# A change to a kernel

A Trainium2 kernel in raw Bass. Each change is traced through the code before it is run; then its result is given, and at the end why.

## The inputs

From the reference program:

~~~python
D_MODEL = 1024
BATCH = 1
SEQ = 256
DEPTH = 1
N_META = 16
D_MIX = D_MODEL
D_HYENA = D_MIX // 2
D_HGRN = D_MIX - D_HYENA
HYENA_ORDER = 2
SHORT_CONV = 3
FILTER_EMB = 33
FILTER_BANDS = (FILTER_EMB - 1) // 2
FILTER_HIDDEN = 64
DECAY_TARGET = 1e-2
FAST_DECAY_PCT = 0.3
SLOW_DECAY_PCT = 1.5
HGRN_HEAD_DIM = 128
HGRN_HEADS = D_HGRN // HGRN_HEAD_DIM
CHUNK = 64
N_GROUPS = 8
EXPERTS_PER_GROUP = 8
N_EXPERTS = N_GROUPS * EXPERTS_PER_GROUP
TOP_K = 2
D_EXPERT = D_MODEL // 2
MOE_BLOCK = 128
D_HYENA_PROJ = (HYENA_ORDER + 1) * D_HYENA
D_HGRN_PROJ = 5 * D_HGRN
D_IN_PROJ = D_HYENA_PROJ + D_HGRN_PROJ
EPS = 1e-6
DEPTH_2 = 2
N_MEM = 256
N_BRANCH = 5
BRANCH_WIDTH = D_MODEL // 2
N_HEADS = 4
HEAD_DIM = BRANCH_WIDTH // N_HEADS
SB_BLOCK = 128
GMLP_BLOCK = 128
GM_GROUPS = 4
CONV_WIDTH = 4
ROPE_BASE = 10000.0
_first_inputs = second_inputs
_narrow_inputs = second_inputs
_drawn_inputs = setup_inputs
def setup_inputs(seed=0):
    out = dict(first_inputs(seed))
    for name, value in second_inputs(seed + 1).items():
        if name != "x":
            out[name + "_2"] = value
    return out
def setup_inputs(seed=0):
    import zlib
    import numpy as np
    out = dict(_drawn_inputs(seed))
    spreads = {}
    factors = {'lb_bwd': 4.615,
     'b_fgate_2': 26.088,
     'hgrn_norm': 3.975,
     'filt_freq': 3.375,
     'hyena_norm': 2.772,
     'norm_ffn': 3.011}
    for name, (base, spread) in spreads.items():
        noise = np.random.default_rng([zlib.crc32(name.encode()), seed]).standard_normal(out[name].shape)
        drawn = base * np.exp(spread * noise) if base else spread * noise
        out[name] = jnp.asarray(drawn.astype(out[name].dtype))
    for name, factor in factors.items():
        out[name] = (out[name] * factor).astype(out[name].dtype)
    return out
~~~

## The kernel

This version passes the check below. Parts that the changes do not touch are left out, as marked.

~~~python
import math
from contextlib import ExitStack
import numpy as np
import concourse.bass as bass
from concourse import mybir
F32 = mybir.dt.float32
I32 = mybir.dt.int32
ALU = mybir.AluOpType
ACT = mybir.ActivationFunctionType
AX = mybir.AxisListType.X
P = 128
D = 1024
KD = D // P
SEQ = 256
META = 16
T = META + SEQ
HALF = D // 2
HY = 3 * HALF // P
# ... lines 19 to 24 left out
NF = T
TW = [P, P, T - 2 * P]
NE, NG, EPG = 64, 8, 8
# ... lines 28 to 31 left out
LAYERS = 2
NH, HD = 4, 128
# ... lines 34 to 49 left out
LEAD, WOVEN, STRIPS = 8, 24, 32
# ... lines 51 to 54 left out
HEAD_SUMS = ((3, 0), (3, 1), (2, 1), (6, 0))
# ... lines 56 to 62 left out
SHARED_W = 28300
class Pack:
    def __init__(self):
        self.parts, self.at, self.n = [], {}, 0
# ... lines 67 to 70 left out
        self.at[name] = (self.n, a.shape[1])
# ... lines 72 to 79 left out
def shape_constants():
# ... lines 81 to 95 left out
    half = HD // 2
# ... lines 97 to 116 left out
    for at, kt, qs in ((0, 0, np.arange(SEQ)), (SEQ, 1, np.arange(P, SEQ))):
# ... lines 118 to 172 left out
class Chain:
    def __init__(self, eng, sem):
        self.eng, self.sem, self.base, self.n = eng, sem, 0, 0
# ... lines 176 to 178 left out
    def link(self, ins):
        self.tick(ins)
        self.eng.wait_ge(self.sem, self.base + self.n)
    def turn(self, i, per, start):
        self.base, self.n = start + i * per, 0
    def end_turn(self, per):
        assert self.n == per, (self.sem, self.n)
class Layout:
    def __init__(self, arena, at=0):
        self.arena, self.at = arena, at
    def take(self, *dims):
        n = int(np.prod(dims))
        v = self.arena[:, self.at:self.at + n]
        self.at += n
        if len(dims) == 2:
            v = v.rearrange("p (a b) -> p a b", b=dims[1])
        elif len(dims) == 3:
            v = v.rearrange("p (a b c) -> p a b c", b=dims[1], c=dims[2])
        return v
def norm_squares(act, src, squares, done):
    act.activation(squares, src, ACT.Square).then_inc(done, 1)
def norm_sum(pe, ones, squares, n, out, done):
    for k in range(n):
        last = pe.matmul(out, ones, squares[:, k, :], start=(k == 0), stop=(k == n - 1))
    last.then_inc(done, 1)
def norm_rstd(act, chain, out, total, width, eps, done):
    chain.link(act.activation(out, total, ACT.Ln, bias=eps, scale=1.0 / width))
    act.activation(out, out, ACT.Exp, scale=-0.5).then_inc(done, 1)
def build_program(nc, d, spot):
    with ExitStack() as ctx:
        named = {}
        def sem(name):
            if name not in named:
                named[name] = nc.alloc_semaphore(name)
            return named[name]
        ring = ctx.enter_context(nc.sbuf_tensor("ring", [P, RING, WSLOT], F32))
        arena = ctx.enter_context(nc.sbuf_tensor("arena", [P, SHARED_W], F32))
        rounds = ctx.enter_context(nc.sbuf_tensor("rounds", [P, 2], I32))
        pos_i = ctx.enter_context(nc.sbuf_tensor("pos_i", [P, SEQ], I32))
        ps = ctx.enter_context(nc.psum_tensor("ps", [P, 8, 512], F32))
# ... lines 219 to 225 left out
        rstd = lay.take(T)
# ... lines 227 to 229 left out
        free_at = lay.at
# ... lines 231 to 233 left out
        def P1(name, i=None, rows=P):
            at, w = spot["first"][name]
            return param1[0:rows, at:at + w] if i is None else param1[0:rows, at + i:at + i + 1]
        ident, ones, eps = C("ident"), C("ones"), C("eps")
# ... lines 238 to 240 left out
        conv = m1.take(HY, T)
# ... lines 242 to 249 left out
        def xr(v):
            return v.rearrange("p a b -> p (a b)")
# ... lines 252 to 298 left out
        ly.at = kept_at
        rt_q, rt_k, rt_v = ly.take(4, SEQ), ly.take(4, SEQ), ly.take(2, HALF)
        ly.at = kept_at + 2 * KD * SEQ
        hn_mem = ly.take(SEQ)
# ... lines 303 to 309 left out
        mem_t0 = kept.take(KD, SEQ)
# ... lines 311 to 359 left out
        def P2(l, name, i=0, rows=P, row=0):
            at, w = spot["layer"][name]
            return param2[row:row + rows, l * w_param2 + at + i:l * w_param2 + at + i + 1]
# ... lines 363 to 380 left out
        def layer_unit(sp, u):
            width = 3072 if any(plan.merge_unit <= u < plan.out_unit for plan in plans) else WSLOT
            sp.dma_start(unit_slot(u)[:, 0:width], d["w_layers"][u, :, 0:width]).then_inc(w3_in[u % RING2], 16)
        def layers_sync(sp):
# ... lines 385 to 388 left out
            for k in range(0, KD, 2):
                sp.wait_ge(sem("x_out"), (LAYERS - 1) * KD + k + 2)
                sp.dma_start(out[:, k:k + 2, :], x_tok[:, k:k + 2, :]).then_inc(sem("out"), 16)
            sp.wait_ge(sem("out"), 16 * KD // 2)
        def layers_pe(pe):
            for plan in plans:
# ... lines 395 to 470 left out
                for hd in range(NH):
# ... lines 472 to 475 left out
                    bank = ps[:, 4 + hd % 2, :]
                    pe.matmul(bank[:, 0:3 * P], C("notbefore"), sb_sp, start=True, stop=False, skip_group_check=True)
                    pe.matmul(bank[:, P:SEQ], ones, sb_sp[:, SEQ:3 * P], start=False, stop=True, skip_group_check=True).then_inc(sem("sr_ps"), 1)
# ... lines 479 to 549 left out
                for hd in range(NH):
# ... lines 551 to 557 left out
                    causal_sum(ps[:, 4 + hd % 2, SEQ:2 * SEQ], lambda kt: ones, ml_w[:, hd % 2, :]).then_inc(sem("mo_ps"), 1)
# ... lines 559 to 570 left out
                for i, src in enumerate((rt_q, rt_q, rt_k, rt_k)):
                    pe.matmul(ps[:, 2 + i, :], C("rot"), xr(src[:, 2 * (i % 2):2 * (i % 2) + 2, :]), start=True, stop=True).then_inc(sem("rr_ps"), 1)
# ... lines 573 to 626 left out
                pe.matmul(ps[:, 2, 0:SEQ], ones, post_sq[:, 0, :], start=True, stop=True).then_inc(sem("ss_post"), 1)
        def layers_act(act):
# ... lines 629 to 631 left out
            for plan in plans:
# ... lines 633 to 635 left out
                def take(name, i, dst, scale=None):
                    j = job(name, i)
                    job_done(act, j)
                    src = ps[:, j % 2, :] if name in ON_TOKENS else ps[:, j % 2, 0:SEQ]
                    if name == "sb_v":
                        scale = pre_col[:, i:i + 1]
                    ins = act.copy(dst, src) if scale is None else act.mul(dst, src, scale)
                    ins.then_inc(sem(f"job_out{j % 2}"), 1)
                def exp_neg(name, i):
                    j = job(name, i)
                    job_done(act, j)
                    act.activation(esig[:, j % 2, :], ps[:, j % 2, 0:SEQ], ACT.Exp, scale=-1.0).then_inc(sem("jexp"), 1)
                if l == 0:
                    for k in range(KD):
                        act.activation(an[:, k, :], x_tok[:, k, :], ACT.Square, scale=P1("norm_final", k)).then_inc(sem("sq_pre"), 1)
                        act.activation(post_sq[:, k, :], x_tok[:, k, :], ACT.Square).then_inc(sem("sq_last"), 1)
                else:
                    for k in range(KD):
                        act.wait_ge(sem("x_out"), (l - 1) * KD + k + 1)
                        act.mul(x_gain[:, k, :], x_tok[:, k, :], P2(l, "norm_pre", k)).then_inc(sem("x_gain"), 1)
                        act.activation(an[:, k, :], x_tok[:, k, :], ACT.Square).then_inc(sem("sq_pre"), 1)
                for dst, name in ((w_if, "w_if"), (gm_ws, "gm_ws")):
                    act.dma_start(xr(dst), d[name][l]).then_inc(sem("in_layer"), 16)
                act.dma_start(xr(gm_rows), d["gm_rows"][l].partition_broadcast(P)).then_inc(sem("in_rows"), 16)
                if l == 0:
                    act.dma_start(late, d["late"]).then_inc(sem("in_late"), 16)
                    act.dma_start(xr(mem_raw), d["mem"]).then_inc(sem("in_mem_again"), 16)
                w("ss_pre", 1, 1)
                norm_rstd(act, lc, rstd[:, 0:SEQ], ps[:, 3, 0:SEQ], D, eps if l else C("eps_squared"), sem("pre_r"))
                if l == 0:
                    norm_rstd(act, lc, esig[:, 0, :], ps[:, 3, SEQ:2 * SEQ], D, eps, sem("final_r"))
                w("col_ps", 1, 1)
                act.copy(pre_col, ps[:, 2, 0:2]).then_inc(sem("pre_col"), 1)
# ... lines 669 to 681 left out
                act.activation(gm_mv[:, :, 1], gm_mv[:, :, 1], ACT.Exp, scale=-0.5).then_inc(sem("gm_r"), 1)
                for i in range(4):
                    take("sb_k", i, sb_k[:, i, :])
                def sb_softplus(hd):
                    w("sz_ps", NH, hd + 1)
                    act.copy(sb_z[:, hd % 2, :], ps[:, 2 + hd % 2, 0:3 * P]).then_inc(sem("sb_zc"), 1)
# ... lines 688 to 692 left out
                    act.activation(sb_sp, sb_sp, ACT.Ln, bias=ones[:, 0:1]).then_inc(sem("sb_ln"), 1)
# ... lines 694 to 697 left out
                for hd in range(NH):
# ... lines 699 to 702 left out
                    act.activation(sb_w, sb_w, ACT.Exp).then_inc(sem("sb_e"), 1)
# ... lines 704 to 718 left out
                for hd in range(NH):
                    take("ml_q", hd, wide[:, hd, 3:3 + SEQ])
                    w("xt_ps", NH, hd + 1)
                    act.copy(xr(xa_t[:, hd % 2]), ps[:, 4 + hd % 2, :]).then_inc(sem("xa_t"), 1)
# ... lines 723 to 726 left out
                act.activation(wide_flat, ml_qk, ACT.Exp, scale=-1.0).then_inc(sem("ml_qke"), 1)
# ... lines 728 to 730 left out
                act.activation(wide_flat, wide_flat, ACT.Exp, scale=-1.0).then_inc(sem("ml_qks"), 1)
# ... lines 732 to 734 left out
                act.activation(ml_g[0:4, 2, :], ml_g[0:4, 2, :], ACT.Ln, bias=ones[0:4, 0:1]).then_inc(sem("mg_l"), 1)
                take("ml_v", 1, ml_v[:, 1, :])
                for i in range(4):
                    j = job("ml_o", i)
                    job_done(act, j)
                    act.activation(ml_o[:, i, :], ps[:, j % 2, 0:SEQ], ACT.Exp, scale=-1.0).then_inc(sem(f"job_out{j % 2}"), 1)
                w("mg_r", 2, 2)
                act.activation(ml_rows[0:4, SEQ:2 * SEQ], ml_rows[0:4, SEQ:2 * SEQ], ACT.Exp).then_inc(sem("mg_e"), 1)
                w("mc_ps", 1, 1)
                act.copy(ml_col, ps[:, 3, 0:8]).then_inc(sem("ml_col"), 1)
                def ml_decays(hd):
                    w("ml_dx", 2 * NH, 2 * hd + 2)
                    act.activation(ml_w[:, hd % 2, :], ml_w[:, hd % 2, :], ACT.Exp).then_inc(sem("ml_de"), 1)
                    if hd >= 2:
                        w("ml_h", NH, hd - 1)
                    act.copy(ml_exm[:, hd % 2, :], ps[:, 2 + 4 * (hd % 2), SEQ:2 * SEQ]).then_inc(sem("ml_exm"), 1)
# ... lines 751 to 754 left out
                for hd in range(NH):
# ... lines 756 to 760 left out
                    act.activation(hn_sq[:, hd, :], ml_q[:, hd, :], ACT.Square).then_inc(sem("mlh_sq"), 1)
                def head_rstd(tag, at):
                    w(f"{tag}_var", 1, 1)
                    link(act.activation(xr(hn_r), ps[:, at:at + 2, :].rearrange("p a b -> p (a b)"), ACT.Ln, bias=eps))
                    act.activation(xr(hn_r), xr(hn_r), ACT.Exp, scale=-0.5).then_inc(sem(f"{tag}_r"), 1)
# ... lines 766 to 771 left out
                act.activation(xr(gm_u), xr(gm_u), ACT.Gelu_apprx_tanh).then_inc(sem("gm_gelu"), 1)
                act.preload_act_table_set(LN_EXP)
                for hd in range(NH):
# ... lines 775 to 777 left out
                    act.activation(hn_sq[:, hd, :], rt_q[:, hd, :], ACT.Square).then_inc(sem("rth_sq"), 1)
                for p in range(PAIRS):
# ... lines 780 to 786 left out
                    act.activation(esig[:, p % 2, :], ps[:, j % 2, 0:SEQ], ACT.Exp, scale=-1.0).then_inc(sem(f"job_out{j % 2}"), 1)
                    if p == 1:
                        head_rstd("rth", 2)
                for i in range(KD):
                    j = plan.out_at + i
                    job_done(act, j)
                    act.activation(post_sq[:, i, :], ps[:, j % 2, 0:SEQ], ACT.Square).then_inc(sem("post_sq"), 1)
                    act.copy(post[:, i, :], ps[:, j % 2, 0:SEQ]).then_inc(sem(f"job_out{j % 2}"), 1)
                w("ss_post", 1, 1)
                norm_rstd(act, lc, rstd[:, 0:SEQ], ps[:, 2, 0:SEQ], D, eps, sem("post_r"))
        def layers_dve(dve):
# ... lines 798 to 800 left out
            for plan in plans:
# ... lines 802 to 816 left out
                if l == 0:
                    for k in range(KD):
                        dve.tensor_scalar(x_gain[:, k, :], x_tok[:, k, :], P1("norm_final", k), P2(l, "norm_pre", k), ALU.mult, ALU.mult).then_inc(sem("x_gain"), 1)
# ... lines 820 to 831 left out
                if l == 0:
                    dve.scalar_tensor_tensor(an[:, 0, :], post_sq[:, 0, :], EPS, an[:, 0, :], ALU.mult, ALU.add).then_inc(sem("pre_sum"), 1)
                w("pre_r", 1, 1)
                for k in range(KD):
                    dve.tensor_tensor(an[:, k, :], x_gain[:, k, :], rstd[:, 0:SEQ], ALU.mult).then_inc(sem("pre_n"), 1)
                link(dve.tensor_scalar(keyneg, C("keymask"), BIG, -BIG, ALU.mult, ALU.add))
                if l:
                    dve.wait_ge(sem("in_mem_again"), 16)
                    for k in range(KD):
                        dve.scalar_tensor_tensor(mem_t[:, k, :], mem_raw[:, k, :], P2(l, "mem_norm", k), hn_mem, ALU.mult, ALU.mult).then_inc(sem("mem_n"), 1)
                else:
                    dve.wait_ge(sem("final_r"), 1)
                    for k in range(KD):
                        dve.scalar_tensor_tensor(x_tok[:, k, :], x_tok[:, k, :], P1("norm_final", k), esig[:, 0, :], ALU.mult, ALU.mult).then_inc(sem("x_kept"), 1)
# ... lines 846 to 938 left out
                dve.tensor_scalar(g1, ps[FG:FG + 4, 2, 0:SEQ], P2(l, "b_f", rows=4, row=FG), None, ALU.add).then_inc(sem("mg_x"), 1)
# ... lines 940 to 973 left out
                def head_scale(src, tag, y, done):
                    w(f"{tag}_r", 1, 1)
                    link(dve.tensor_tensor(xr(src), xr(src), xr(hn_r), ALU.mult))
                    dve.tensor_tensor(xr(y), xr(y), xr(src), ALU.mult).then_inc(sem(done), 1)
# ... lines 978 to 1004 left out
                for p in range(PAIRS):
# ... lines 1006 to 1020 left out
                    if p == 1:
# ... lines 1022 to 1025 left out
                        dve.tensor_tensor(xr(y_all[:, 2]), xr(y_all[:, 2]), xr(gm_u), ALU.mult).then_inc(sem("gm_y"), 1)
# ... lines 1027 to 1034 left out
                for k in range(0, KD, 2):
                    tick(dve.scalar_tensor_tensor(post[:, k, :], post[:, k, :], P2(l, "norm_post", k), rstd[:, 0:SEQ], ALU.mult, ALU.mult))
                    link(dve.scalar_tensor_tensor(post[:, k + 1, :], post[:, k + 1, :], P2(l, "norm_post", k + 1), rstd[:, 0:SEQ], ALU.mult, ALU.mult))
                    for i in (k, k + 1):
                        dve.tensor_tensor(x_tok[:, i, :], x_tok[:, i, :], post[:, i, :], ALU.add).then_inc(sem("x_out"), 1)
                w("x_out", KD, KD)
        spectra = m1.take(3, 4, HALF)
        assert m1.at <= SHARED_W, m1.at
        m4 = Layout(filt.rearrange("p a b c -> p (a b c)"))
        zt = m4.take(3, HALF)
        yf = m4.take(3, 2, HALF)
        prod = m4.take(2, HALF)
        assert m4.at <= 3 * 4 * HALF
        m5 = Layout(ring[:, RING - 3, :])
# ... lines 1049 to 1053 left out
        assert m5.at <= WSLOT
        vt = [m1.take(HALF) for _ in range(NCH - 1)] + [m4.take(HALF)]
        assert m1.at <= SHARED_W and m4.at <= 3 * 4 * HALF
        head_sq, hyena_sq = (spectra[:, i, 0:2, :].rearrange("p a b -> p (a b)").rearrange("p (a b) -> p a b", b=SEQ) for i in range(2))
        def strip_of(n):
            return 4 * UNIT_ORDER[n // 4] + n % 4
        def late_evacuated(eng, n):
            eng.wait_ge(sem("late_out"), n - WOVEN + 1 if n < WOVEN + 4 else 4 + 2 * (n - WOVEN - 3))
        e1 = Layout(arena, free_at)
        xn = e1.take(2, D)
        logits = e1.take(2, NG + NE)
        pick = e1.take(2, NE)
        slot_of = e1.take(2, NE)
        chosen = e1.take(2, NE)
        small = e1.take(24, 16)
        onehot = e1.take(2, P)
        weighted = e1.take(2, P)
        xg = e1.take(KD, P)
        back = e1.take(SEQ)
        gate_e = e1.take(FE)
# ... lines 1074 to 1085 stand in the diff
        block = block_one.enter_context(nc.Block())
        def job_evacuated(eng, j):
            eng.wait_ge(sem(f"strip_out{j % 2}"), j // 2 + 1)
        def strip_at(j):
            return ps[:, j % 2, 0:T]
        @block.sync
        def _(sp):
            sp.dma_start(xr(h), d["h"]).then_inc(sem("in_h"), 16)
            sp.dma_start(const, d["const"]).then_inc(sem("in_const"), 16)
            sp.dma_start(param1, d["param1"]).then_inc(sem("in_param1"), 16)
            sp.dma_start(feat[0:33, 0:T], d["features"][0:33, 0:T]).then_inc(sem("in_feat"), 16)
            sp.dma_start(fw1[0:33, :], d["filt_w1"]).then_inc(sem("in_feat"), 16)
            sp.dma_start(fw2[0:64, :], d["filt_w2"]).then_inc(sem("in_feat"), 16)
            for u, unit in enumerate(UNIT_ORDER):
                if u >= 3:
                    sp.wait_ge(sem("strip"), 4 * (u - 2))
                sp.dma_start(ring[:, SLOT1[u % 3], :], d["w_first"][unit]).then_inc(sem(f"w1_in{u % 3}"), 16)
                if u == 0:
                    sp.dma_start(fw3[0:64, :, :], d["filt_w3"].rearrange("k (a b) -> k a b", b=HALF)).then_inc(sem("in_w3"), 16)
                    sp.dma_start(xr(window), d["features"][:, T:T + 3 * HALF]).then_inc(sem("in_w3"), 16)
                if u == 1:
                    sp.dma_start(pos_i[:, :], d["positions"].partition_broadcast(P)).then_inc(sem("in_pos"), 16)
                    for l in range(LAYERS):
                        sp.dma_start(param2[:, l * w_param2:(l + 1) * w_param2], d["param2"][l]).then_inc(sem("in_param2"), 16)
                    sp.dma_start(four.rearrange("p a b c -> p (a b c)"), d["fourier"]).then_inc(sem("in_four"), 16)
            def expert_unit(v, g, free):
                s = (v + 2) % RING
                sp.wait_ge(sem("unit_free"), free + v + 1)
                src = d["w_experts"][bass.ds(g * 12 + v, 1), :, :].rearrange("a p n -> (a p) n")
# ... lines 1115 to 1120 stand in the diff
                expert_unit(v, 0, 0)
            sp.wait_ge(sem("rounds"), 1)
            n_rounds = sp.value_load(rounds[0:1, 0:1], min_val=1, max_val=SEQ // CAP)
            with sp.Fori(1, n_rounds * NGRP) as it:
                g = sp.snap(it % NGRP)
                for v in range(12):
                    expert_unit(v, g, it * 12)
            for u in range(RING2):
                sp.wait_ge(sem("unit_free"), n_rounds * (NGRP * 12) + (SLOT2[u] - 2) % RING + 1)
                layer_unit(sp, u)
        @block.tensor
        def _(pe):
# ... lines 1133 to 1136 left out
            def strip(n):
                w = weights(n)
                if n < WOVEN:
                    if n >= 2:
                        job_evacuated(pe, n - 2)
                    out = strip_at(n)
                else:
                    if n > WOVEN:
# ... lines 1145 to 1151 left out
            norm_sum(pe, ones, a, KD, ps[:, 3, 0:T], sem("ss_mix"))
# ... lines 1153 to 1163 left out
            for tt in range(3):
# ... lines 1165 to 1187 left out
            def conv_stage(n):
# ... lines 1189 to 1197 left out
                elif k < 4:
                    ft = k - 1
                    pe.wait_ge(sem("zt"), 3 * (o + 1))
                    if 3 * o + ft >= 1:
                        pe.wait_ge(sem("yf"), 3 * o + ft)
# ... lines 1203 to 1207 left out
                else:
                    c = k - 4
                    pe.wait_ge(sem("yf"), 3 * (o + 1))
# ... lines 1211 to 1230 left out
            def head_sum(hd):
                bank, half = HEAD_SUMS[hd]
                pe.wait_ge(sem("sq_head"), hd + 1)
                pe.matmul(ps[:, bank, half * SEQ:(half + 1) * SEQ], ones, head_sq[:, hd, :], start=True, stop=True).then_inc(sem("ss_head"), 1)
            def between(it, i):
                kind, n = BETWEEN[2 * it + i]
                if kind == "conv":
# ... lines 1238 to 1242 left out
            def mixed(k):
                return conv[:, k, META:T] if k < 4 else hg[:, k - 4, META:T]
            for it in range(2 * NH):
# ... lines 1246 to 1254 left out
                for c in range(NCH):
                    last = pe.matmul(ps[0:CHH, 6, c * CHH:(c + 1) * CHH], f_kk[:, b, c * CHH:(c + 1) * CHH],
                                     f_q[:, b, c * CHH:(c + 1) * CHH], start=(c == 0), stop=(c == NCH - 1), skip_group_check=True)
                last.then_inc(sem("scores_ps"), 1)
                for i in range(NCH - 1):
                    c = i + bwd
                    last = pe.transpose(ps[0:CHH, 7, i * P:(i + 1) * P], f_kk[:, b, c * CHH:(c + 1) * CHH], ident)
# ... lines 1262 to 1264 left out
                if it >= 1:
                    pe.wait_ge(sem("state"), it)
                for i in range(NCH - 1):
                    c = i + bwd
                    last = pe.matmul(ps[:, 0, i * P:(i + 1) * P], kd_t[0:CHH, i, :], vt[c][0:CHH, hd * P:(hd + 1) * P],
                                     start=(i == 0), stop=(i == NCH - 2), skip_group_check=True)
                last.then_inc(sem("state_ps"), 1)
                between(it, 1)
                if it == 2 * NH - 1:
# ... lines 1274 to 1279 stand in the diff
                    pe.wait_ge(sem("head"), hd)
                for c in range(NCH):
                    last = pe.matmul(ps[:, out, c * CHH:(c + 1) * CHH], vt[c][0:CHH, hd * P:(hd + 1) * P],
                                     sc_m[0:CHH, b, c * CHH:(c + 1) * CHH], start=(c == 0 and not bwd), stop=False, skip_group_check=True)
                    if c != (NCH - 1 if bwd else 0):
                        i = c if bwd else c - 1
                        last = pe.matmul(ps[:, out, c * CHH:(c + 1) * CHH], states[:, b, i * P:(i + 1) * P],
                                         f_q[:, b, c * CHH:(c + 1) * CHH], start=False, stop=False, skip_group_check=True)
                last.then_inc(sem("scan_ps"), 1)
# ... lines 1289 to 1293 left out
            pe.wait_ge(sem("mixed_hy"), 4)
            pe.wait_ge(sem("mixed_hg"), NH - 1)
            for n in range(4):
                for k in range(KD - 1):
                    pe.matmul(ps[:, 4 + n // 2, n % 2 * SEQ:(n % 2 + 1) * SEQ], w_out[n][:, k, :], mixed(k),
                              start=(k == 0 and n % 2 == 0), stop=False, skip_group_check=True)
                if n == 0:
                    head_sum(NH - 1)
            pe.wait_ge(sem("mixed_hg"), NH)
            pe.sem_inc(sem("unit_free"), 4)
# ... lines 1304 to 1335 stand in the diff
            pe.matmul(ps[:, 7, 2 * NE:3 * NE], ones, chosen[:, 0, :], start=True, stop=False)
            pe.matmul(ps[:, 7, 2 * NE:3 * NE], ones, chosen[:, 1, :], start=False, stop=True).then_inc(sem("slots_ps"), 1)
            def expert_group(it, mem_job=None):
                pe.wait_ge(sem("onehot"), it + 1)
                for k in range(KD):
                    for tt in range(2):
                        last = pe.matmul(ps[:, 4 + k // 4, (k % 4) * P:(k % 4 + 1) * P], xn[:, tt, k * P:(k + 1) * P],
                                         onehot[:, tt, :], start=(tt == 0), stop=(tt == 1))
                last.then_inc(sem("gather_ps"), 1)
                for tt in range(2):
                    last = pe.transpose(ps[:, 7, tt * P:(tt + 1) * P], weighted[:, tt, :], ident)
                last.then_inc(sem("back_ps"), 1)
                pe.wait_ge(sem("xg"), 2 * it + 2)
                for v in range(8):
# ... lines 1350 to 1356 left out
                    last.then_inc(sem("unit_free"), 1)
                    if v == 3 and mem_job is not None:
                        pe.wait_ge(sem("in_mem_w"), 32)
                        pe.wait_ge(sem("mem_t0"), KD)
                        t = mem_w[mem_job // NH].rearrange("p (s k m) -> p s k m", s=4, k=KD)
                        for k in range(KD):
                            if mem_job < NH:
                                last = pe.matmul(ps[:, 6, 0:SEQ], t[:, mem_job, k, :], mem_t0[:, k, :], start=(k == 0), stop=(k == KD - 1))
                            else:
                                m = mem_job - NH
                                last = pe.matmul(ps[:, 6, :], mem_t0[:, k, m * P:(m + 1) * P], t[:, :, k, :], start=(k == 0), stop=(k == KD - 1))
# ... lines 1368 to 1371 left out
                for c in range(FE // P):
                    last = pe.transpose(ps[:, 6, c * P:(c + 1) * P], mid[:, c * P:(c + 1) * P], ident)
                last.then_inc(sem("mid_ps"), 1)
                pe.wait_ge(sem("mid_t"), it + 1)
                for v in range(8, 12):
                    s = (v + 2) % RING
                    pe.wait_ge(sem(f"w2_in{s}"), it * 32 + (v // RING + 1) * 16)
                    w = ring[:, s, :].rearrange("p (e n) -> p e n", n=D)
# ... lines 1380 to 1383 left out
                    last.then_inc(sem("unit_free"), 1)
# ... lines 1385 to 1396 left out
        def _(act):
            ac = Chain(act, sem("act_chain"))
            act.preload_act_table_set(LN_EXP)
            act.wait_ge(sem("in_h"), 16)
            norm_squares(act, xr(h), xr(a), sem("sq_mix"))
            act.wait_ge(sem("in_const"), 16)
            act.wait_ge(sem("ss_mix"), 1)
            norm_rstd(act, ac, rstd, ps[:, 3, 0:T], D, eps, sem("rstd_mix"))
            act.wait_ge(sem("hid_arg"), 1)
            act.activation(hid[0:64, :], hid[0:64, :], ACT.Sin).then_inc(sem("hid_act"), 1)
            def log_forget(it):
                hd, bwd, b = it // 2, it % 2, it % 2
                act.activation(f_rel[:, b, :], hg[:, 4 + 4 * bwd + hd, :], ACT.Ln, bias=lb[:, bwd, 0, hd:hd + 1],
                               scale=lb[:, bwd, 1, hd:hd + 1]).then_inc(sem("log_f"), 1)
            def scan_exp(it):
                b = it % 2
                act.wait_ge(sem("cum"), it + 1)
                act.activation(f_q[:, b, :], f_rel[:, b, :], ACT.Exp).then_inc(sem("scan_exp"), 1)
                act.activation(f_kk[:, b, :], f_rel[:, b, :], ACT.Exp, scale=-1.0).then_inc(sem("scan_exp"), 1)
                act.activation(decay[:, b, :], decay[:, b, :], ACT.Exp).then_inc(sem("scan_exp"), 1)
            for n in range(WOVEN + 1):
# ... lines 1418 to 1421 left out
                if n == 20:
                    act.wait_ge(sem("strip_out0"), 7)
# ... lines 1424 to 1426 left out
                if n == LEAD:
                    for i in range(12):
                        o, part, ft = i // 6, i // 3 % 2, i % 3
                        act.wait_ge(sem("spectrum_ps"), i + 1)
                        act.copy(spectra[0:TW[ft], ft, 2 * o + part, :], ps[0:TW[ft], 4 + i % 4, :]).then_inc(sem("spectrum"), 1)
                    act.wait_ge(sem("rope_arg"), 1)
                    act.activation(xr(rope), xr(rope), ACT.Sin).then_inc(sem("rope"), 1)
                    act.preload_act_table_set(LN_EXP)
                    act.wait_ge(sem("lb_diff"), 1)
                    act.activation(lb[:, :, 0, :], lb[:, :, 0, :], ACT.Exp).then_inc(sem("lb_exp"), 1)
                act.wait_ge(sem("strip"), n + 1)
                if n == WOVEN:
                    act.wait_ge(sem("convolved"), 5)
                    act.copy(padded[:, j % 4, 1:T + 1], ps[:, 3, 0:T]).then_inc(sem("late_out"), 1)
                elif j < HY:
# ... lines 1442 to 1445 left out
                    act.copy(padded[:, j % 4, 1:T + 1], strip_at(n)).then_inc(sem(f"strip_out{n % 2}"), 1)
                elif 24 <= j < 28:
                    act.copy(hg[:, j - HY, :], strip_at(n)).then_inc(sem(f"strip_out{n % 2}"), 1)
                else:
                    act.activation(sig[:, n % 2, :], strip_at(n), ACT.Exp, scale=-1.0).then_inc(sem("strip_exp"), 1)
            for c in range(NCH):
                act.wait_ge(sem("vt_ps"), c + 1)
                act.copy(vt[c][0:CHH, :], ps[0:CHH, 6 + c % 2, :]).then_inc(sem("vt"), 1)
            def head_squares(hd):
                act.wait_ge(sem("head"), hd + 1)
                act.activation(head_sq[:, hd, :], hg[:, 4 + hd, META:T], ACT.Square).then_inc(sem("sq_head"), 1)
            def head_rstd(hd):
                act.wait_ge(sem("ss_head"), hd + 1)
                bank, half = HEAD_SUMS[hd]
                norm_rstd(act, ac, head_sq[:, hd, :], ps[:, bank, half * SEQ:(half + 1) * SEQ], P, eps, sem("rstd_head"))
            def between(it, i):
# ... lines 1462 to 1466 left out
                if j < HY:
                    act.wait_ge(sem("convolved"), j - 3)
                    act.copy(padded[:, j % 4, 1:T + 1], ps[:, 3, 0:T]).then_inc(sem("late_out"), 1)
                else:
# ... lines 1471 to 1473 left out
                    act.activation(sig[:, c % 2, :], ps[:, 3, 0:T], ACT.Exp, scale=-1.0).then_inc(sem("late_out"), 1)
                    act.copy(hg[:, 16 + c, :], ps[:, 3, 0:T]).then_inc(sem("late_out"), 1)
            act.wait_ge(sem("strip_out0"), WOVEN // 2)
            act.wait_ge(sem("strip_out1"), WOVEN // 2)
            for it in range(2 * NH):
                if it < 2 * NH - 1:
                    log_forget(it + 1)
                act.wait_ge(sem("keys_ps"), it + 1)
                if it >= 1:
                    act.wait_ge(sem("state_ps"), it)
                act.copy(xr(kd_t[0:CHH]), ps[0:CHH, 7, 0:(NCH - 1) * P]).then_inc(sem("keys_t"), 1)
                between(it, 0)
                if it < 2 * NH - 1:
# ... lines 1487 to 1492 stand in the diff
                    head_rstd(1)
                    act.wait_ge(sem("z"), 12)
                    act.activation(hyena_sq, conv[:, 0:4, META:T], ACT.Square).then_inc(sem("sq_hy"), 1)
                between(it, 1)
            act.wait_ge(sem("ss_head"), 3)
            act.wait_ge(sem("ss_hy"), 1)
            norm_rstd(act, ac, rstd[:, 0:SEQ], ps[:, 2, 0:SEQ], HALF, eps, sem("rstd_hy"))
            head_rstd(2)
            head_squares(NH - 1)
# ... lines 1502 to 1524 stand in the diff
                act.wait_ge(sem("unit_free"), it * 12 + 6 + 4)
                act.activation(gate_e, ps[:, 0, :], ACT.Exp, scale=-1.0).then_inc(sem("gate_exp"), 1)
                if mem_job is not None:
                    act.wait_ge(sem("mem_ps"), mem_job + 1)
                    if mem_job < NH:
                        act.copy(mem_k0[:, mem_job, :], ps[:, 6, 0:SEQ]).then_inc(sem("mem_kv"), 1)
                    else:
                        act.copy(mem_v0[:, mem_job - NH, :], ps[:, 6, :]).then_inc(sem("mem_kv"), 1)
                act.wait_ge(sem("mid_ps"), it + 1)
                act.copy(xr(mid_t), ps[:, 6, :]).then_inc(sem("mid_t"), 1)
# ... lines 1535 to 1541 left out
        def _(dve):
# ... lines 1543 to 1546 left out
            def short_conv(j):
                if j < LEAD:
                    job_evacuated(dve, j)
                else:
                    late_evacuated(dve, WOVEN + j - LEAD)
                src = padded[:, j % 4, :]
                y = conv[:, j, :]
                link(dve.tensor_scalar(y, src[:, 0:T], P1("conv_w", j), P1("conv_b", j), ALU.mult, ALU.add))
                link(dve.scalar_tensor_tensor(y, src[:, 1:T + 1], P1("conv_w", HY + j), y, ALU.mult, ALU.add))
                dve.scalar_tensor_tensor(y, src[:, 2:T + 2], P1("conv_w", 2 * HY + j), y, ALU.mult, ALU.add).then_inc(sem("convolved"), 1)
# ... lines 1557 to 1562 left out
            for k in range(KD):
                dve.scalar_tensor_tensor(a[:, k, :], h[:, k, :], P1("norm_mix", k), rstd, ALU.mult, ALU.mult).then_inc(sem("normed_mix"), 1)
            for i in range(2):
                dve.wait_ge(sem("hid"), i + 1)
                ph, wr = hid[0:64, :], wrap[0:64, :]
                link(dve.tensor_scalar(ph, ps[0:64, 2, 0:T], P1(f"filt_b{i + 1}", rows=64), P1("filt_freq", rows=64), ALU.add, ALU.mult))
# ... lines 1569 to 1577 left out
            for tt in range(3):
                for c in range(4):
                    dve.wait_ge(sem("filt_ps"), n + 1)
                    dve.tensor_tensor(filt[0:TW[tt], tt, c, :], ps[0:TW[tt], 4 + n % 4, :], window[0:TW[tt], tt, :], ALU.mult).then_inc(sem("filt"), 1)
# ... lines 1582 to 1615 left out
            def conv_stage(n):
                o, k = n // 8, n % 8
                if k == 0:
                    for tt in range(3):
                        dve.wait_ge(sem("zt_ps"), 3 * o + tt + 1)
                        dve.tensor_copy(zt[0:TW[tt], tt, :], ps[0:TW[tt], TURN_BANK[tt], :]).then_inc(sem("zt"), 1)
                elif k < 4:
# ... lines 1623 to 1638 left out
                    dve.tensor_tensor(ys, ys, t2, ALU.add).then_inc(sem("yf"), 1)
                    dve.wait_ge(sem("yf"), n + 1)
                else:
# ... lines 1642 to 1646 left out
                    dve.tensor_tensor(z, z, conv[:, 4 * (o + 1) + c, :], ALU.mult).then_inc(sem("z"), 1)
# ... lines 1648 to 1709 left out
            for it in range(2 * NH):
# ... lines 1711 to 1725 left out
                for n, i in enumerate(chunks):
# ... lines 1727 to 1741 left out
            dve.wait_ge(sem("gate"), NH)
            dve.wait_ge(sem("z"), 12)
            dve.wait_ge(sem("rstd_hy"), 1)
            for c in range(4):
                dve.scalar_tensor_tensor(conv[:, c, META:T], conv[:, c, META:T], P1("hyena_norm", c), rstd[:, 0:SEQ], ALU.mult, ALU.mult).then_inc(sem("mixed_hy"), 1)
            save_head(2 * NH - 1)
            head_scale(2)
            head_scale(NH - 1)
            for c in range(KD):
# ... lines 1751 to 1765 stand in the diff
                return v.to_broadcast([P, 2, n])
            def first_max(values, best, hot, t1):
                link(dve.tensor_reduce(best, values, AX, ALU.max))
                link(dve.tensor_tensor(t1, values, bc(best, 8), ALU.is_ge))
                link(dve.scalar_tensor_tensor(t1, t1, -64.0, eight, ALU.mult, ALU.add))
                link(dve.tensor_reduce(first, t1, AX, ALU.min))
                link(dve.tensor_tensor(hot, t1, bc(first, 8), ALU.is_equal))
            eight = C("eight").unsqueeze(1).to_broadcast([P, 2, 8])
            g_hot, e_sel, e1_hot, e2_hot, t1 = sm(3), sm(4), sm(5), sm(6), sm(8)
# ... lines 1775 to 1781 stand in the diff
            link(dve.tensor_tensor(pick.rearrange("p t (g e) -> p t g e", g=NG), le.rearrange("p t (g e) -> p t g e", g=NG),
                                   g_hot.unsqueeze(3).to_broadcast([P, 2, NG, EPG]), ALU.mult))
            for tt in range(2):
                (link if tt else tick)(dve.tensor_reduce(e_sel[:, tt, :], pick[:, tt, :].rearrange("p (g e) -> p e g", g=NG), AX, ALU.add))
            first_max(e_sel, e1_max, e1_hot, t1)
            link(dve.scalar_tensor_tensor(e_sel, e1_hot, -BIG, e_sel, ALU.mult, ALU.add))
            first_max(e_sel, e2_max, e2_hot, t1)
            dve.tensor_tensor(second, e2_max, e1_max, ALU.subtract).then_inc(sem("route_arg"), 1)
            def spread(out, per_expert):
                for tt in range(2):
                    ins = dve.tensor_tensor(out[:, tt, :].rearrange("p (g e) -> p g e", g=NG), g_hot[:, tt, :].unsqueeze(2).to_broadcast([P, NG, EPG]),
                                            per_expert[:, tt, :].unsqueeze(1).to_broadcast([P, NG, EPG]), ALU.mult)
                    (link if tt else tick)(ins)
# ... lines 1795 to 1801 stand in the diff
            link(dve.reciprocal(w1, w1))
            link(dve.tensor_tensor(w2, w1, second, ALU.mult))
            link(dve.tensor_tensor(e1_hot, e1_hot, bc(w1, 8), ALU.mult))
            link(dve.tensor_tensor(e2_hot, e2_hot, bc(w2, 8), ALU.mult))
            link(dve.tensor_tensor(e1_hot, e1_hot, e2_hot, ALU.add))
            spread(pick, e1_hot)
            dve.wait_ge(sem("slots_ps"), 1)
            link(dve.scalar_tensor_tensor(xr(slot_of), ps[:, 7, 0:2 * NE], 1.0, xr(chosen), ALU.add, ALU.mult))
            link(dve.tensor_scalar(xr(slot_of), xr(slot_of), -1.0, None, ALU.add))
            link(dve.tensor_reduce(first[:, 0, :], ps[:, 7, 2 * NE:3 * NE], AX, ALU.max))
# ... lines 1812 to 1819 left out
            with dve.Fori(0, n_rounds) as r:
                with dve.Fori(0, NGRP) as g:
                    it = dve.snap(r * NGRP + g)
                    mc.turn(it, per, 0)
                    for tt in range(2):
                        mc.tick(dve.tensor_tensor(onehot[:, tt, :].rearrange("p (e s) -> p e s", e=GRP), slots,
                                                  slot_of[:, tt, bass.ds(g * GRP, GRP)].unsqueeze(2).to_broadcast([P, GRP, CAP]), ALU.is_equal))
                    dve.wait_ge(mc.sem, mc.base + mc.n)
                    for tt in range(2):
                        ins = dve.tensor_tensor(weighted[:, tt, :].rearrange("p (e s) -> p e s", e=GRP), onehot[:, tt, :].rearrange("p (e s) -> p e s", e=GRP),
                                                pick[:, tt, bass.ds(g * GRP, GRP)].unsqueeze(2).to_broadcast([P, GRP, CAP]), ALU.mult)
                    ins.then_inc(sem("onehot"), 1)
                    dve.wait_ge(sem("gather_ps"), it + 1)
                    for j in range(2):
                        dve.tensor_copy(xr(xg[:, 4 * j:4 * j + 4, :]), ps[:, 4 + j, :]).then_inc(sem("xg"), 1)
# ... lines 1835 to 1839 left out
                    dve.wait_ge(sem("unit_free"), it * 12 + 6 + 8)
                    dve.tensor_tensor(mid, gate_e, ps[:, 1, :], ALU.mult).then_inc(sem("mid"), 1)
                    dve.wait_ge(sem("unit_free"), it * 12 + 6 + 12)
                    for half in range(2):
                        dve.tensor_copy(y_slot[:, half * 512:(half + 1) * 512], ps[:, 2 + half, :]).then_inc(sem("y_slot"), 1)
# ... lines 1845 to 1851 left out
                dve.tensor_scalar(xr(slot_of), xr(slot_of), -float(CAP), None, ALU.add).then_inc(sem("round_end"), 1)
# ... lines 1853 to 1884 left out
def layout(a):
# ... lines 1886 to 1893 left out
    router = np.concatenate([a["w_router_group"][0], a["w_router_expert"][0].reshape(D, NE)], axis=1)
# ... lines 1895 to 1949 left out
~~~

## The check

Each version is built for the chip and then run in the instruction-level simulator with its race detector on. The run must end, and the outputs must be finite and agree with the reference within bounds. A version can fail by a data race, a semaphore race, a deadlock, NaN or inf, wrong values, a read of memory that it has not written, or a refusal by the build. The simulator fills memory that was never written with NaN and refuses most reads of bytes that still belong to an earlier tile.

## Change 1, to the kernel above

~~~diff
--- before.py
+++ after.py
@@ -1074,12 +1074,16 @@
         mid = e1.take(FE)
         mid_t = e1.take(FE // P, P)
         y_slot = e1.take(D)
-        router = Layout(arena, e1.at - KD * (NG + NE)).take(KD, NG + NE)
+        router = Layout(arena, free_at).take(KD, NG + NE)
+        assert KD * (NG + NE) <= 3 * NF
+        tok_col = rstd[:, SEQ:SEQ + 2]
         assert e1.at == free_at + EXPERT_W, e1.at - free_at
         mem_w_at = SHARED_W - 2 * WSLOT
         assert kept_end <= mem_w_at
         mem_w = [arena[:, mem_w_at + i * WSLOT:mem_w_at + (i + 1) * WSLOT] for i in range(2)]
-        mem_sq = xr(conv[:, 4:HY, :])[:, 0:KD * SEQ].rearrange("p (a b) -> p a b", b=SEQ)
+        mem_first = spectra[:, 2, :, :].rearrange("p a b -> p (a b)").rearrange("p (a b) -> p a b", b=SEQ)
+        mem_sq = [spectra[:, i, 2:4, :].rearrange("p a b -> p (a b)").rearrange("p (a b) -> p a b", b=SEQ) for i in range(2)]
+        out_sq = xr(conv[:, 4:HY, :])[:, 0:KD * SEQ].rearrange("p (a b) -> p a b", b=SEQ)
         x_tok = h[:, :, META:T]
         an = a[:, :, 0:SEQ]
         block_one = ExitStack()
@@ -1115,6 +1119,7 @@
                 sp.dma_start(ring[:, s, :], src).then_inc(sem(f"w2_in{s}"), 16)
             for v in range(4):
                 expert_unit(v, 0, 0)
+            sp.wait_ge(sem("mem_t0"), KD)
             for i in range(2):
                 sp.dma_start(mem_w[i], d["w_mem"][i]).then_inc(sem("in_mem_w"), 16)
             for v in range(4, 12):
@@ -1274,6 +1279,10 @@
                     pe.wait_ge(sem("sq_hy"), 1)
                     norm_sum(pe, ones, hyena_sq, 4, ps[:, 2, 0:SEQ], sem("ss_hy"))
                     head_sum(2)
+                    pe.wait_ge(sem("sq_mem"), 2)
+                    for k in range(KD):
+                        last = pe.matmul(ps[:, 7, 0:SEQ], ones, mem_sq[k // 4][:, k % 4, :], start=(k == 0), stop=(k == KD - 1))
+                    last.then_inc(sem("ss_mem"), 1)
                 pe.wait_ge(sem("scores"), it + 1)
                 pe.wait_ge(sem("state"), it + 1)
                 if hd >= 1 and not bwd:
@@ -1304,32 +1313,42 @@
             for n in range(4):
                 pe.matmul(ps[:, 4 + n // 2, n % 2 * SEQ:(n % 2 + 1) * SEQ], w_out[n][:, KD - 1, :], mixed(KD - 1),
                           start=False, stop=(n % 2 == 1), skip_group_check=True).then_inc(sem("strip"), 1)
+            def route(c):
+                pe.wait_ge(sem("gained"), c + 1)
+                for tt in range(2):
+                    last = pe.matmul(ps[:, 2, tt * (NG + NE):(tt + 1) * (NG + NE)], an[:, c, tt * P:(tt + 1) * P], router[:, c, :],
+                                     start=(c == 0 and tt == 0), stop=(c == KD - 1), skip_group_check=True)
+                if c == KD - 1:
+                    last.then_inc(sem("logits_ps"), 1)
+                for tt in range(2):
+                    last = pe.transpose(ps[:, (3, 6, 4, 5)[c // 4 * 2 + tt], c % 4 * P:(c % 4 + 1) * P], an[:, c, tt * P:(tt + 1) * P], ident)
+                    if c % 4 == 3:
+                        last.then_inc(sem("xn_ps"), 1)
+                pe.wait_ge(sem("sq_ffn"), c + 1)
+                for tt in range(2):
+                    last = pe.matmul(ps[:, 7, tt:tt + 1], out_sq[:, c, tt * P:(tt + 1) * P], ones[:, 0:1],
+                                     start=(c == 0 and tt == 0), stop=(c == KD - 1), skip_group_check=True)
+                if c == KD - 1:
+                    last.then_inc(sem("ss_ffn"), 1)
             for n in range(4, KD):
                 if n >= 6:
                     job_evacuated(pe, WOVEN + n - 2)
                 for k in range(KD):
                     last = pe.matmul(ps[:, n % 2, 0:SEQ], w_out[n][:, k, :], mixed(k), start=(k == 0), stop=(k == KD - 1))
                 last.then_inc(sem("strip"), 1)
-            pe.wait_ge(sem("sq_mem"), 1)
-            norm_sum(pe, ones, mem_sq, KD, ps[:, 4, 0:SEQ], sem("ss_mem"))
-            pe.wait_ge(sem("sq_ffn"), 1)
-            pe.sem_inc(sem("unit_free"), 2)
-            norm_sum(pe, ones, a[:, :, 0:SEQ], KD, ps[:, 2, 0:SEQ], sem("ss_ffn"))
-            pe.wait_ge(sem("normed_ffn"), KD)
-            pe.wait_ge(sem("in_router"), 16)
-            for tt in range(2):
-                for k in range(KD):
-                    last = pe.matmul(ps[:, 7, tt * (NG + NE):(tt + 1) * (NG + NE)], a[:, k, tt * P:(tt + 1) * P], router[:, k, :],
-                                     start=(k == 0), stop=(k == KD - 1))
-            last.then_inc(sem("logits_ps"), 1)
-            n = 0
-            for tt in range(2):
-                for k in range(KD):
-                    if n >= 4:
-                        pe.wait_ge(sem("xn"), n - 3)
-                    pe.transpose(ps[:, 3 + n % 4, 0:P], a[:, k, tt * P:(tt + 1) * P], ident).then_inc(sem("xn_ps"), 1)
-                    n += 1
+                if n == 5:
+                    pe.wait_ge(sem("in_router"), 16)
+                    pe.wait_ge(sem("rstd_mem"), 1)
+                    for c in range(4):
+                        route(c)
+                if n == 6:
+                    route(4)
+                if n == 7:
+                    pe.sem_inc(sem("unit_free"), 2)
+                    for c in range(5, KD):
+                        route(c)
             pe.wait_ge(sem("chosen"), 1)
+            pe.wait_ge(sem("tok_col"), 1)
             pe.matmul(ps[:, 7, 0:NE], C("before"), chosen[:, 0, :], start=True, stop=True)
             pe.matmul(ps[:, 7, NE:2 * NE], ones, chosen[:, 0, :], start=True, stop=False)
             pe.matmul(ps[:, 7, NE:2 * NE], C("before"), chosen[:, 1, :], start=False, stop=True)
@@ -1487,6 +1506,13 @@
                     scan_exp(it + 1)
                 if it in (2, 4, 6):
                     head_squares(it // 2 - 1)
+                if it == 4:
+                    act.wait_ge(sem("yf"), 6)
+                    act.dma_start(xr(mem_first), d["mem"]).then_inc(sem("in_mem"), 16)
+                    act.dma_start(xr(router), d["router"]).then_inc(sem("in_router"), 16)
+                if it >= 6:
+                    act.wait_ge(sem("in_mem"), 16)
+                    act.activation(mem_sq[it - 6], mem_first[:, 4 * (it - 6):4 * (it - 5), :], ACT.Square).then_inc(sem("sq_mem"), 1)
                 if it == 6:
                     act.wait_ge(sem("ss_head"), 2)
                     head_rstd(0)
@@ -1502,23 +1528,22 @@
             head_rstd(NH - 1)
             act.wait_ge(sem("mixed_hg"), NH)
             act.wait_ge(sem("mixed_hy"), NH)
-            act.dma_start(xr(mem_t0), d["mem"]).then_inc(sem("in_mem"), 16)
-            act.wait_ge(sem("in_mem"), 16)
-            norm_squares(act, mem_t0, mem_sq, sem("sq_mem"))
-            act.wait_ge(sem("strip_out0"), 16)
-            act.wait_ge(sem("strip_out1"), 16)
-            act.dma_start(xr(router), d["router"]).then_inc(sem("in_router"), 16)
-            norm_squares(act, x_tok, an, sem("sq_ffn"))
             act.wait_ge(sem("ss_mem"), 1)
-            norm_rstd(act, ac, hn_mem, ps[:, 4, 0:SEQ], D, eps, sem("rstd_mem"))
+            norm_rstd(act, ac, hn_mem, ps[:, 7, 0:SEQ], D, eps, sem("rstd_mem"))
+            for c in range(KD):
+                job_evacuated(act, WOVEN + c)
+                act.activation(out_sq[:, c, :], x_tok[:, c, :], ACT.Square).then_inc(sem("sq_ffn"), 1)
             act.wait_ge(sem("ss_ffn"), 1)
-            norm_rstd(act, ac, rstd[:, 0:SEQ], ps[:, 2, 0:SEQ], D, eps, sem("rstd_ffn"))
-            for n in range(2 * KD):
+            norm_rstd(act, ac, tok_col, ps[:, 7, 0:2], D, eps, sem("tok_col"))
+            act.wait_ge(sem("tok_col"), 1)
+            for n, bank in enumerate((3, 6, 4, 5)):
+                tt, half = n % 2, n // 2
                 act.wait_ge(sem("xn_ps"), n + 1)
-                act.copy(xn[:, n // KD, (n % KD) * P:(n % KD + 1) * P], ps[:, 3 + n % 4, 0:P]).then_inc(sem("xn"), 1)
+                act.activation(xn[:, tt, half * 512:(half + 1) * 512], ps[:, bank, :], ACT.Copy, scale=tok_col[:, tt:tt + 1]).then_inc(sem("xn"), 1)
             act.wait_ge(sem("route_arg"), 1)
-            act.activation(small[:, 4:6, 0:8], small[:, 4:6, 0:8], ACT.Exp).then_inc(sem("route_exp"), 1)
-            act.activation(small[:, 14:16, 0:1], small[:, 14:16, 0:1], ACT.Exp).then_inc(sem("route_exp"), 1)
+            for tt in range(2):
+                act.activation(small[:, 4 + tt, 0:8], small[:, 4 + tt, 0:8], ACT.Exp, scale=tok_col[:, tt:tt + 1]).then_inc(sem("route_exp"), 1)
+                act.activation(small[:, 14 + tt, 0:1], small[:, 14 + tt, 0:1], ACT.Exp, scale=tok_col[:, tt:tt + 1]).then_inc(sem("route_exp"), 1)
             def expert_group(it, mem_job=None):
                 act.wait_ge(sem("back_ps"), it + 1)
                 act.copy(back, ps[:, 7, 0:SEQ]).then_inc(sem("back"), 1)
@@ -1751,15 +1776,15 @@
                 dve.wait_ge(sem("strip"), STRIPS + ((c | 1) if c < 4 else c) + 1)
                 out = ps[:, 4 + c // 2, c % 2 * SEQ:(c % 2 + 1) * SEQ] if c < 4 else ps[:, c % 2, 0:SEQ]
                 dve.tensor_tensor(h[:, c, META:T], h[:, c, META:T], out, ALU.add).then_inc(sem(f"strip_out{c % 2}"), 1)
-            dve.wait_ge(sem("ss_ffn"), 1)
-            dve.wait_ge(sem("rstd_ffn"), 1)
-            for k in range(KD):
-                dve.scalar_tensor_tensor(an[:, k, :], x_tok[:, k, :], P1("norm_ffn", k), rstd[:, 0:SEQ], ALU.mult, ALU.mult).then_inc(sem("normed_ffn"), 1)
-            dve.wait_ge(sem("rstd_mem"), 1)
-            dve.wait_ge(sem("in_mem"), 16)
-            dve.wait_ge(sem("in_param2"), 16 * LAYERS)
-            for k in range(KD):
-                dve.scalar_tensor_tensor(mem_t0[:, k, :], mem_t0[:, k, :], P2(0, "mem_norm", k), hn_mem, ALU.mult, ALU.mult).then_inc(sem("mem_t0"), 1)
+                job_evacuated(dve, WOVEN + c)
+                dve.tensor_scalar(an[:, c, :], x_tok[:, c, :], P1("norm_ffn", c), None, ALU.mult).then_inc(sem("gained"), 1)
+                if c == 3:
+                    dve.wait_ge(sem("rstd_mem"), 1)
+                    dve.wait_ge(sem("in_mem"), 16)
+                    dve.wait_ge(sem("in_param2"), 16 * LAYERS)
+                if 3 <= c < 7:
+                    for k in (2 * c - 6, 2 * c - 5):
+                        dve.scalar_tensor_tensor(mem_t0[:, k, :], mem_first[:, k, :], P2(0, "mem_norm", k), hn_mem, ALU.mult, ALU.mult).then_inc(sem("mem_t0"), 1)
             def sm(i, n=8):
                 return small[:, 2 * i:2 * i + 2, 0:n]
             def bc(v, n):
@@ -1775,7 +1800,7 @@
             g_max, e1_max, e2_max, second, first, total, top = (sm(i, 1) for i in (0, 1, 9, 7, 10, 11, 3))
             total, w1, w2 = small[:, 22:24, 0:1], small[:, 22:24, 1:2], small[:, 22:24, 2:3]
             dve.wait_ge(sem("logits_ps"), 1)
-            link(dve.tensor_copy(xr(logits), ps[:, 7, 0:2 * (NG + NE)]))
+            link(dve.tensor_copy(xr(logits), ps[:, 2, 0:2 * (NG + NE)]))
             lg, le = logits[:, :, 0:NG], logits[:, :, NG:NG + NE]
             first_max(lg, g_max, g_hot, t1)
             link(dve.tensor_tensor(sm(2), lg, bc(g_max, 8), ALU.subtract))
@@ -1795,7 +1820,7 @@
             link(dve.tensor_tensor(t1, e1_hot, e2_hot, ALU.add))
             spread(chosen, t1)
             dve.nop().then_inc(sem("chosen"), 1)
-            dve.wait_ge(sem("route_exp"), 2)
+            dve.wait_ge(sem("route_exp"), 4)
             link(dve.tensor_reduce(total, sm(2), AX, ALU.add))
             link(dve.tensor_scalar(w1, second, 1.0, None, ALU.add))
             link(dve.tensor_tensor(w1, w1, total, ALU.mult))
~~~

### Trace

1. Hunks, in order.
   - Aliases: `router` moves to `free_at`. `tok_col` is `rstd[:, 256:258]`. `mem_first` and `mem_sq` lie in `spectra`. `out_sq` lies in `conv[:, 4:HY]`.
   - sync: `mem_w` loads wait `mem_t0` >= 8.
   - PE at it=7: memory squares are summed into bank 7.
   - PE after the first four output jobs: `route(c)` uses banks 2, 3, 6, 4, 5 and 7. `sem_inc(unit_free, 2)` moves into n == 7. `tok_col` is awaited before the slot matmuls.
   - ACT: mem and router DMAs at it=4, `sq_mem` at it=6 and 7, then eight `out_sq` squares, `tok_col`, four `xn` copies and four exps.
   - DVE: `gained` and `mem_t0` are woven into the residual loop. Logits come from bank 2. `route_exp` is awaited at 4.

2. Who still holds the router's bytes? `router` is 8*72 = 576 floats, under 3*272 = 816. The first-phase owner of those 816 floats is in left-out lines. Within e1, `xn` takes the first 2048 floats and so overlaps `router`. The first `xn` write follows `tok_col`, which follows `ss_ffn`. That increment is on a matmul issued after every router matmul, and the Trainium skill's TensorE page says matmuls complete in program order. The overlap inside e1 closes.

3. `mem_first` is 4*512 = 2048 = 8*256 floats. ACT issues its DMA after `yf` >= 6, and DVE increments `yf` once for each of three tiles and two orders, so all spectra have been consumed. `mem_sq[i]` uses rows 2:4 of tiles 0 and 1, while `head_sq` and `hyena_sq` use rows 0:2, so they are disjoint. For it=6 the slice is 0:4 and for it=7 it is 4:8, each after `in_mem` >= 16. Whether `yf` can reach 6 while ACT stands at it=4 depends on `BETWEEN`, which is left out.

4. Bank 7 at it=7: `sq_mem` reaches 2 only after ACT's copy of the keys in that bank, by ACT's FIFO. PE then writes `ss_mem`, ACT reads it into `hn_mem`, and PE waits `rstd_mem` before `route(0)` writes bank 7 again. No two engines meet there.

5. Banks in `route`: logits write bank 2 with start only at c=0, tt=0. That clears the bank's bits, so the tt=1 columns overwrite first and accumulate later. Squares in bank 7 follow the same pattern in columns 0 and 1. Transposes for c<4 go to banks 3 and 6, for c>=4 to 4 and 5. Banks 4 and 5 were read by DVE for c=0..3, and `gained` >= 5 follows those reads. Bank 6's last head sum was read before `mixed_hg` reached 4. These close.

6. Do the counts block? `job_evacuated(act, 24)` asks `strip_out0` >= 13, which DVE reaches at c=0 from 12. c=7 asks `strip_out1` >= 16, also reached. DVE's c=3 increments `gained` to 4 before it waits `rstd_mem`, so `route(0..3)` can run. PE n=6 asks `strip_out0` >= 15 (c=0,2,4), and c=4 needs only strip 37, posted at n=4. n=7 asks `strip_out1` >= 15, and c=5 needs strip 38, posted at n=5. There is no cycle in this loop.

7. Values: logits of x times gain are compared without the token's rstd, which is positive, so the argmax is unchanged. Both exponents receive `scale=tok_col[:, tt:tt+1]`: `small[:, 4+tt]` is `sm(2)` and `small[:, 14+tt]` is `second`. Four increments match the wait for 4. `xn` has tokens on partitions and is scaled by the same column after ACT waits `tok_col` >= 1. The [P, 1] scale is a legal ScalarE operand. The formula closes.

8. Can DVE overwrite `out_sq` while PE reads it? If `conv` follows the 816 floats, `out_sq` spans 1904..3952 from `free_at`. Logits through `small` span 2048..2960 and touch only c=0..4. Those square matmuls precede the `logits_ps` matmul of c=7 on PE. The c=7 slice, 3696..3952, meets only `xg`, written after `gather_ps`. Under that layout it closes.

9. sync's `mem_w` loads overwrite the tail of the arena. `mem_t0` >= 8 comes at c=6 with k=6,7, the last reads of `mem_first`. `mem_sq` was read before `ss_mem`, which precedes `rstd_mem`. `head_sq` was consumed by `head_scale`, earlier on DVE. This closes for the printed tenants.

10. Which wait went with the old `unit_free` increment? Formerly `pe.wait_ge(sem("sq_ffn"), 1)` preceded `pe.sem_inc(sem("unit_free"), 2)`. ACT posted `sq_ffn` only after `strip_out0` and `strip_out1` reached 16, so all eight output jobs had finished and been read. Now n == 7 issues eight matmuls reading `w_out[7]`, puts `strip` on the last, and immediately executes `pe.sem_inc(sem("unit_free"), 2)`. The nearest earlier wait is `job_evacuated(pe, 29)`, before those matmuls.

11. Does queue order cover it? The Trainium skill's PSUM page says sequencer-only instructions, semaphore ops among them, wait only for earlier instructions to be dispatched, so such an increment is not a completion signal. `unit_free` goes 4 to 6. sync's `expert_unit(4,...)` needs 5 and loads slot (4+2)%6 = 0; `expert_unit(5,...)` needs 6 and loads slot 1. RING = 6 follows from 12 units giving 32 per `w2_in` semaphore. The `w_out` placement is left out, but these two credits were the ones held until the output jobs ended, while four others were released before n=4..7 ran.

12. Does another wait on sync supply the order? The new `mem_t0` >= 8 follows DVE's c=6, which needs strip 39, the n=6 job. Strip 40, the n=7 job, is not required. The DMA into the ring can therefore be issued while n=7 matmuls still read `w_out[7]`. Nothing printed orders the write after the read.

13. Forecast: bank use, counts and the rescaled router hold as far as printed. The likely first failure is the ring slot refilled after a sequencer increment that does not cover the final output matmuls, a data race. Uncertainty remains in the left-out slot map and `BETWEEN` order.

Verdict before the run: it fails with a data race (chance of passing: 42 in 100).

### Result

The version failed with a data race.

~~~text
RaceCondition: Single-core race (core 0)
WRITE(ring) without proper synchronization with prior op READ(ring) which is PE instruction #677, but this WRITE is only synchronized with PE instructions through #670. The current op is SDMA packets on HWDGE queue of SP (qSPDynamicHW) engines 0,1,2,3,4,5,6,7,8,9,10,11,12,13,14,15 (#29 on engine 0).
Prior Instruction I-1128 :  PE Matmult wait:S[strip_out1]>=15 out=[dt.float32@ps_set+512:[[4096, 128], [1, 256]]] in=[dt.float32@arena_set+10906:[[28300, 128], [1, 256]], dt.float32@ring_set+7168:[[24576, 128], [1, 128]]] start_tensor_calc=True stop_tensor_calc=False tile_size=(128, 128) tile_position=(0, 0) 
Current Instruction I-95 :  SP DMACopy wait:S[unit_free]>=6 out=[dt.float32@ring_set+4096:[[24576, 128], [1, 4096]]] in=[dt.float32@in_w_experts_set+2621440:[[4096, 128], [1, 4096]]] queue=qSPDynamicHW mode=Copy oob_is_err=True cce_op=AluOpType.bypass single_packet=False ant_dge_precooked=True  update:S[w2_in1]+=16
~~~

## Trying a fix

Steps 10 to 12 found it: PE #677 is the first n == 7 matmul, reading ring+7168, while SP's refill at ring+4096 needs only `unit_free` >= 6. Its synchronized #670 ends n == 6. The increment must wait for `strip` 40.

~~~diff
--- before.py
+++ after.py
@@ -1345,4 +1345,5 @@
                     route(4)
                 if n == 7:
+                    pe.wait_ge(sem("strip"), STRIPS + KD)
                     pe.sem_inc(sem("unit_free"), 2)
                     for c in range(5, KD):
~~~

`strip` reaches 32 + 8 = 40 on the last n == 7 matmul, already issued, so the wait depends on nothing later and adds no cycle. Matmuls complete in order, so both credits then cover every `w_out` read. DVE already waits for the same count at c == 7. The remaining risk is a second fault further on, in the reused arena bytes, the exponents or left-out `xn` waits; printed lines show none. Chance of passing: 82 in 100.

The patched version passed the check.

The run confirms that the direct wait ends the race; it was not run on a chip. The patch cures the fault, giving up PE's overlap of the n == 7 matmuls' completion with issuing `route(5)`. "needs only `unit_free` >= 6" is false: SP first waits `mem_t0` >= 8. "must wait for `strip` 40" is too narrow: `gained` >= 8 implies it. #670 ends the n == 6 job, not the branch, where `route(4)` follows.

## Why change 1 failed

`unit_free` is the credit for refilling a ring slot, so where no other wait of SP covers the slot's last reader, it may be given only once that reader has completed. The Trainium skill's PSUM page denies that a sequencer increment shows this by itself. Before the change, the wait on `sq_ffn` supplied it, since all eight output jobs had then been evacuated. In the failing version a chip is exposed too: weights can be overwritten while being read.

The trace in hindsight. Steps 10 to 12 decided it: the lost `sq_ffn` wait, the dispatch-only increment, and `mem_t0` ending at strip 39. The result settles one thing left open: `w_out[7]` does lie in slot 1, since 7168 is between 4096 and 8192. It also confirms the trace's `RING` = 6, since 24576 / 4096 = 6. Step 11 rested on the left-out slot map, step 3 on `BETWEEN`, step 2 on the left-out first-phase owner of the router's bytes, and step 8 on an assumed layout. The patched version passing shows that the last three did not fail the check. The trace named no second fault, and the run showed none.

To carry over. When a standalone `sem_inc` that frees a buffer moves, find the completion wait that stood before it, and check that the last reader's completion is still ordered before the refill: by a wait or an explicit drain at the new place, by a wait on the engine that refills, or by putting the increment on the last reader itself.
